# A change to a kernel

A Trainium2 kernel in Tile for eight cores. Each change is traced through the code before it is run; then its result is given, and at the end why.

## The reference

~~~python
import math
import jax, jax.numpy as jnp
from jax import lax
import numpy as np
D_MODEL = 1024
BATCH = 1
SEQ = 512
DEPTH = 2
MIX_WIDTH = D_MODEL
ATTN_HEADS = 8
ATTN_HEAD_DIM = 64
ATTN_DIM = ATTN_HEADS * ATTN_HEAD_DIM
CONV_DIM = D_MODEL // 4
CONV_WIDTH = 3
POOL_WINDOWS = (2, 4, 8, 16)
N_POOL_GROUPS = len(POOL_WINDOWS)
POOL_DIM = D_MODEL // 4
POOL_GD = POOL_DIM // N_POOL_GROUPS
D_FF = 2816
Q_BLOCK = 128
RMS_EPS = 1e-6
SPLIT_SIZES = (ATTN_DIM, ATTN_DIM, ATTN_DIM, CONV_DIM, CONV_DIM, CONV_DIM, POOL_DIM)
IN_PROJ_WIDTH = sum(SPLIT_SIZES)
SPLIT_POINTS = tuple(int(v) for v in np.cumsum(SPLIT_SIZES)[:-1])
kernel_name = "hybrid_sbattn_shortconv_pool_macaron"
def _rmsnorm(x, g):
    x32 = x.astype(jnp.float32)
    y = x32 * lax.rsqrt(jnp.mean(x32 * x32, axis=-1, keepdims=True) + RMS_EPS)
    return (y * g.astype(jnp.float32)).astype(x.dtype)
def _swiglu(h, w_gate, w_up, w_down):
    return (jax.nn.silu(h @ w_gate) * (h @ w_up)) @ w_down
def _stick_breaking_attention(q, k, v):
    B, S, H, dh = q.shape
    nb = S // Q_BLOCK
    scale = 1.0 / math.sqrt(dh)
    kh = k.transpose(0, 2, 1, 3)
    vh = v.transpose(0, 2, 1, 3)
    q_blocks = q.transpose(0, 2, 1, 3).reshape(B, H, nb, Q_BLOCK, dh).transpose(2, 0, 1, 3, 4)
    k_pos = jnp.arange(S)
    def block(args):
        q_blk, start = args
        q_pos = start + jnp.arange(Q_BLOCK)
        z = jnp.einsum('bhqd,bhkd->bhqk', q_blk, kh).astype(jnp.float32) * scale
        mask = k_pos[None, :] < q_pos[:, None]
        log_keep = jnp.where(mask, jax.nn.log_sigmoid(-z), 0.0)
        between = lax.cumsum(log_keep, axis=3, reverse=True) - log_keep
        a = jnp.where(mask, jnp.exp(jax.nn.log_sigmoid(z) + between), 0.0)
        return jnp.einsum('bhqk,bhkd->bhqd', a.astype(vh.dtype), vh)
    out = lax.map(block, (q_blocks, jnp.arange(nb) * Q_BLOCK))
    return out.transpose(1, 0, 3, 2, 4).reshape(B, S, H * dh)
def _short_conv(gate_b, gate_c, h, conv_w):
    S = h.shape[1]
    u = gate_c * h
    u_pad = jnp.pad(u, ((0, 0), (CONV_WIDTH - 1, 0), (0, 0)))
    y = conv_w[0] * u_pad[:, 0:S] + conv_w[1] * u_pad[:, 1:S + 1] + conv_w[2] * u_pad[:, 2:S + 2]
    return gate_b * y
def _multiscale_pool(p, pool_w, pool_scale):
    B, S, C = p.shape
    p32 = p.astype(jnp.float32).reshape(B, S, N_POOL_GROUPS, POOL_GD)
    cs0 = jnp.pad(jnp.cumsum(p32, axis=1), ((0, 0), (1, 0), (0, 0), (0, 0)))
    count_base = jnp.arange(1, S + 1, dtype=jnp.float32)
    outs = []
    for gi, w in enumerate(POOL_WINDOWS):
        lagged = jnp.pad(cs0[:, :S + 1 - w, gi], ((0, 0), (w - 1, 0), (0, 0)))
        mean = (cs0[:, 1:, gi] - lagged) / jnp.minimum(count_base, w)[None, :, None]
        outs.append(mean - p32[:, :, gi])
    d = jnp.stack(outs, axis=2).astype(p.dtype)
    y = jnp.einsum('bsgc,gcd->bsgd', d, pool_w).reshape(B, S, C)
    return y * pool_scale
def _mixer(h, w_in, conv_w, pool_w, pool_scale, w_out):
    B, S, _ = h.shape
    proj = h @ w_in
    q, k, v, gate_b, gate_c, conv_h, pool_in = jnp.split(proj, SPLIT_POINTS, axis=-1)
    q = q.reshape(B, S, ATTN_HEADS, ATTN_HEAD_DIM)
    k = k.reshape(B, S, ATTN_HEADS, ATTN_HEAD_DIM)
    v = v.reshape(B, S, ATTN_HEADS, ATTN_HEAD_DIM)
    attn = _stick_breaking_attention(q, k, v)
    conv = _short_conv(gate_b, gate_c, conv_h, conv_w)
    pool = _multiscale_pool(pool_in, pool_w, pool_scale)
    return jnp.concatenate([attn, conv, pool], axis=-1) @ w_out
def setup_float32(seed: int = 0) -> dict:
    key = jax.random.key(0)
    ks = jax.random.split(key, 11)
    f32 = jnp.float32
    x = jax.random.normal(ks[0], (BATCH, SEQ, D_MODEL), f32)
    norm_g = 1.0 + 0.05 * jax.random.normal(ks[1], (DEPTH, 6, D_MODEL), f32)
    ffn_w_gate = jax.random.normal(ks[2], (DEPTH, 2, D_MODEL, D_FF), f32) * D_MODEL ** -0.5
    ffn_w_up = jax.random.normal(ks[3], (DEPTH, 2, D_MODEL, D_FF), f32) * D_MODEL ** -0.5
    ffn_w_down = jax.random.normal(ks[4], (DEPTH, 2, D_FF, D_MODEL), f32) * D_FF ** -0.5
    w_in = jax.random.normal(ks[5], (DEPTH, D_MODEL, IN_PROJ_WIDTH), f32) * D_MODEL ** -0.5
    conv_w = jax.random.normal(ks[6], (DEPTH, CONV_WIDTH, CONV_DIM), f32) * CONV_WIDTH ** -0.5
    pool_w = jax.random.normal(ks[7], (DEPTH, N_POOL_GROUPS, POOL_GD, POOL_GD), f32) * POOL_GD ** -0.5
    pool_scale = 1.0 + 0.05 * jax.random.normal(ks[8], (DEPTH, POOL_DIM), f32)
    w_out = jax.random.normal(ks[9], (DEPTH, MIX_WIDTH, D_MODEL), f32) * MIX_WIDTH ** -0.5
    return {"x": x, "norm_g": norm_g, "ffn_w_gate": ffn_w_gate, "ffn_w_up": ffn_w_up,
            "ffn_w_down": ffn_w_down, "w_in": w_in, "conv_w": conv_w, "pool_w": pool_w,
            "pool_scale": pool_scale, "w_out": w_out}
def reference_float32(x, norm_g, ffn_w_gate, ffn_w_up, ffn_w_down, w_in, conv_w, pool_w, pool_scale, w_out):
    for l in range(DEPTH):
        g = norm_g[l]
        f = _swiglu(_rmsnorm(x, g[0]), ffn_w_gate[l, 0], ffn_w_up[l, 0], ffn_w_down[l, 0])
        x = x + 0.5 * _rmsnorm(f, g[1])
        m = _mixer(_rmsnorm(x, g[2]), w_in[l], conv_w[l], pool_w[l], pool_scale[l], w_out[l])
        x = x + _rmsnorm(m, g[3])
        f = _swiglu(_rmsnorm(x, g[4]), ffn_w_gate[l, 1], ffn_w_up[l, 1], ffn_w_down[l, 1])
        x = x + 0.5 * _rmsnorm(f, g[5])
    return x
_drawn_inputs = setup_float32
def setup_float32(seed=0):
    import zlib
    import numpy as np
    out = dict(_drawn_inputs(seed))
    spreads = {}
    factors = {}
    for name, (base, spread) in spreads.items():
        noise = np.random.default_rng([zlib.crc32(name.encode()), seed]).standard_normal(out[name].shape)
        drawn = base * np.exp(spread * noise) if base else spread * noise
        out[name] = __import__('jax').numpy.asarray(drawn.astype(out[name].dtype))
    for name, factor in factors.items():
        out[name] = (out[name] * factor).astype(out[name].dtype)
    return out
def setup_inputs():
    return {k: jnp.asarray(v).astype(jnp.bfloat16) for k, v in setup_float32(0).items()}
def reference(**inputs):
    out = reference_float32(**{k: v.astype(jnp.float32) for k, v in inputs.items()})
    return jax.tree.map(lambda v: v.astype(jnp.bfloat16), out)
~~~

## The kernel

This version passes the check below. Parts that the changes do not touch are left out, as marked.

~~~python
import numpy as np
import ml_dtypes
from concourse import mybir
import concourse.bass as bass
BF = mybir.dt.bfloat16
F32 = mybir.dt.float32
AF = mybir.ActivationFunctionType
ALU = mybir.AluOpType
GROUPS = [list(range(8))]
CORES = ("core_a", "core_b", "hbm")
D = 1024
SEQ = 512
EPS = 1e-6
RC = 128
NCH = SEQ // RC
F = RC // 8
FTS = (128, 128, 96)
NEG = -1.0e6
RS = 6.75
# ... lines 20 to 30 left out
def _tables():
# ... lines 32 to 34 left out
    ident = (s == q).astype(np.float32)
    ones = np.full((128, 128), RS / D, np.float32)
    mask = np.where(q < s, 0.0, NEG).astype(np.float32)
    common = np.concatenate([ident, ones, mask], 1).astype(bf)
    eps = np.zeros((128, 2, F), np.float64)
    for j, k2 in enumerate((4.0, 1.0)):
        eps[1:, j] = np.float64(bf(8 * k2 * EPS))
        eps[0, j] = D * k2 * EPS - eps[1:, j].sum(0)
    common = np.concatenate([common, eps.reshape(128, 2 * F).astype(bf)], 1)
    bands = []
    for w in (2, 4, 8, 16):
        inside = ((s <= q) & (s > q - w)).astype(np.float32)
        first = inside / np.minimum(q + 1, w) - ident
        diag = inside / w - ident
        prev = ((s - 128) > q - w).astype(np.float32) / w
        bands.append(np.stack([first, diag, prev], 1))
# ... lines 51 to 100 stand in the diff
        self.eng, self.cost, self.deps, self.fn = eng, cost, deps, fn
        self.alloc, self.free, self.ready = alloc, free, ready
# ... lines 103 to 109 stand in the diff
        deps = [d for d in deps if d is not None]
        op = Op(eng, cost, deps, fn, alloc, free, ready)
        for d in deps:
            d.users.append(op)
        op.marks = getattr(fn, '__name__', '') in ('sig', 'vcopy', 'ev', 'sq0', 'keep', 'atcopy')
        op.left, op.rank = len(deps), self.rank
        self.ops.append(op)
        return op
    def order(self):
        for op in reversed(self.ops):
            lat = {"AG": 1900, "RS": 3200}.get(op.eng, op.cost + 150)
            op.prio = lat + max([u.prio for u in op.users], default=0.0)
# ... lines 122 to 128 stand in the diff
            if op.free is not None:
                frees.setdefault(op.free, []).append(op)
        avail = [op for op in self.ops if op.left == 0]
        out = []
        while avail:
            can, sends = [], 1e12
            for op in [max(avail, key=lambda o: o.score)] if ORDER else avail:
                unit = {"AG": "POOL", "RS": "POOL", "LD": "DMA"}.get(op.eng, op.eng)
                t = op.ready
                for d in op.deps:
                    t = max(t, d.done + (self.SAME if d.eng == op.eng else self.LAG)[d.eng])
                if op.alloc:
                    tag = op.alloc[0]
                    took = held[tag]
                    if len(took) >= self.rings[tag]:
                        last = frees[took[-self.rings[tag]]]
                        if any(f.done is None for f in last):
                            continue
                        t = max(t, max(f.done for f in last) + 80)
                if op.eng in ("AG", "RS"):
                    sends = min(sends, t)
                if op.eng == "AG":
                    t = max(t, max(engine[unit] + 400, engine["DMA"]) + 320)
                else:
                    t = max(t, engine[unit])
                can.append((t, op))
            if any(op.eng != "LD" for _, op in can):
                can = [(t, op) for t, op in can if op.eng != "LD" or t + 300 < sends]
            assert can, "no operation can start"
            t0 = min(t for t, _ in can)
            t, op = max(((t, op) for t, op in can if t <= t0 + (40 if op.eng in ("PE", "DVE", "ACT") else 0)),
                        key=lambda z: z[1].score)
            avail.remove(op)
            if op.alloc:
                held[op.alloc[0]].append(op.alloc)
            if op.eng == "AG":
                engine["POOL"] = t + 60
                engine["DMA"] = max(t + 400, engine["DMA"]) + 728
                op.done = engine["DMA"] + 330
            elif op.eng == "RS":
                t += 100
                go = max(t + 400, engine["DMA"]) + 320
# ... lines 171 to 176 stand in the diff
                for p in out:
                    if p[1].eng == "ACT" and p[1].marks and p[1].done <= t - 1000:
                        op.gate = p[1]
            else:
                engine[op.eng] = op.done = t + op.cost
            op.t0 = t
            out.append((t, op))
            for u in op.users:
                u.left -= 1
                if u.left == 0:
                    avail.append(u)
        assert len(out) == len(self.ops)
        return [op for _, op in out]
def act(n):
    return 51 + 0.835 * n
def dve(n):
    return 69 + 1.04 * n
def mm(k, n=128):
    return k * n * 0.516
def kernel(tc, ins, outs):
# ... lines 197 to 203 left out
    def name(s):
        uid[0] += 1
        return f"{s}_{uid[0]}"
    def after(dma, ins_):
        if ins_ is not None:
# ... lines 209 to 211 left out
    with tc.sbuf_pool(name="wts", bufs=1) as wp, tc.sbuf_pool(name="acts", bufs=2) as ap, \
            tc.psum_pool(name="ps", bufs=1) as pp, \
            tc.manual_schedule(engines={mybir.EngineType.PE, mybir.EngineType.SP, mybir.EngineType.Pool,
# ... lines 215 to 218 left out
        common = wp.tile([128, 3 * 128 + 2 * F], BF, name="common")
        ident, ones, maskneg = (common[:, j * 128:(j + 1) * 128] for j in range(3))
        epsv = common[:, 384:384 + 2 * F].rearrange("p (a f) -> p a f", f=F)
# ... lines 222 to 226 left out
        def ffn_loads(l, i):
# ... lines 228 to 234 left out
            for w, src in ((wg, ins["ffn_w_gate"]), (wu, ins["ffn_w_up"])):
                v = src[l, i].rearrange("(t p) f -> p t f", p=128)
                for h in range(2):
                    r.append([(w[:, 4 * h:4 * h + 4, 0:352], v[:, 4 * h:4 * h + 4, :])])
            r.append([(wd[:, 0, :], ins["ffn_w_down"][l, i, 0:128, :])])
            r.append([(wd[:, 1, :], ins["ffn_w_down"][l, i, 128:256, :]),
                      (wd[0:96, 2, :], ins["ffn_w_down"][l, i, 256:352, :])])
            return r
        def mix_loads(l):
# ... lines 244 to 250 left out
            src = ins["w_in"][l].rearrange("(t p) c -> p t c", p=128)
# ... lines 252 to 265 left out
        warm = wp.tile([128, 1], F32, name="warm")
# ... lines 267 to 292 left out
        def bank(tag, dt=F32):
            return pp.tile([128, 512 if dt == F32 else 1024], dt, tag=tag, bufs=RINGS[tag], name=name(tag))
        RINGS = {"T": 6, "st": 1}
        plan = Plan(RINGS)
        add = plan.add
        I32 = mybir.dt.int32
        def rsq(y, mp, w, v, dep, free=None):
            n = dve(F)
            d = add("DVE", n, [dep], lambda: nc.vector.tensor_scalar(
                y().bitcast(I32), mp().bitcast(I32), -0.5, RMAGIC, ALU.mult, ALU.add))
            d = add("DVE", n, [d], lambda: nc.vector.tensor_tensor(w(), y(), y(), op=ALU.mult))
            d = add("DVE", n, [d], lambda: nc.vector.tensor_tensor(w(), w(), mp(), op=ALU.mult))
            d = add("DVE", n, [d], lambda: nc.vector.scalar_tensor_tensor(v(), w(), RB, w(), ALU.add, ALU.mult))
            return add("DVE", n, [d], lambda: nc.vector.scalar_tensor_tensor(y(), v(), RD, y(), ALU.add, ALU.mult), free=free)
# ... lines 307 to 311 left out
        gains = add("DVE", dve(96), [gains_ps], lambda: nc.vector.tensor_copy(
            g[:].rearrange("p a t -> p (a t)"), gains_t.ps[:, 0:96]), free=("T", "gains"))
        hT = {}
        arrive = {}
        xn = [wp.tile([128, D], BF, name=f"xn{b}") for b in range(4)]
        ssq = [wp.tile([128, 4], F32, name=f"ssq{b}") for b in range(4)]
        def first_norm(b, at):
# ... lines 319 to 329 left out
            d = add("DVE", 65, [da, dv], lambda: nc.vector.tensor_tensor(m(), m(), w(), op=ALU.add))
            d = add("DVE", 65, [d], lambda: nc.vector.tensor_scalar(m(), m(), RS / D, RS * EPS, ALU.mult, ALU.add))
# ... lines 332 to 334 left out
                halves.append(add("DVE", 230, [d], (lambda h: lambda: nc.vector.tensor_scalar(
                    xn[b][:, h * 512:(h + 1) * 512], xin[:, b, h * 512:(h + 1) * 512], r(), None, ALU.mult))(h)))
            hT[b] = (ap.tile([128, 8, RC], BF, tag=f"hT{b}", name=f"hTi{b}"), None)
            o_ = hT[b][0]
            ends = []
            for t0, t1, eng in ((0, 4, "DVE"), (4, 7, "ACT"), (7, 8, "DVE")):
                tp = {}
                def tr(t0=t0, t1=t1, tp=tp):
                    tp[0] = bank("T", BF)[:, 0:(t1 - t0) * 128].rearrange("p (j q) -> p j q", q=128)
                    for t in range(t0, t1):
                        nc.tensor.transpose(tp[0][:, t - t0, :], xn[b][:, t * 128:(t + 1) * 128], ident)
# ... lines 346 to 348 left out
                    ends.append(add("DVE", dve(128 * (t1 - t0)), [d, gains], (lambda t0, t1, tp: lambda: nc.vector.tensor_tensor(
                        o_[:, t0:t1, :], tp[0], g[:, 0, t0:t1].unsqueeze(2).to_broadcast([128, t1 - t0, 128]), op=ALU.mult))(t0, t1, tp), free=tag))
# ... lines 351 to 357 left out
        msall = wp.tile([128, NCH * F], F32, name="msall")
        ms = [msall[:, c * F:(c + 1) * F] for c in range(NCH)]
        xready, msready = {}, {}
        def residual():
            tmp = {}
            def tr():
                tmp["xp"] = xp = bank("T", BF)[:, 0:512].rearrange("p (j q) -> p j q", q=64)
                for t in range(8):
                    nc.tensor.transpose(xp[:, t, :], xown[:, t * 128:(t + 1) * 128], ident[0:64, 0:64])
            def xcopy():
                return nc.scalar.copy(xall[:].rearrange("p c t f -> p t c f"), tmp["xp"].rearrange("p t (c f) -> p t c f", f=F))
            def sq():
                tmp["xsq"] = wp.tile([128, 8, 64], BF, name="xsq")
                return nc.scalar.activation(tmp["xsq"][:], tmp["xp"], AF.Square)
            def stat():
                tmp["s0p"] = s0p = bank("st")[:, 0:64]
                for t in range(8):
                    nc.tensor.matmul(s0p, ones, tmp["xsq"][:, t, :], start=(t == 0), stop=(t == 7))
            d = add("PE", 500, [], tr, alloc=("T", "xp"), ready=10000)
            s = add("ACT", act(512), [d], sq, free=("T", "xp"))
            d = add("ACT", act(512), [d], xcopy, free=("T", "xp"))
            s = add("PE", 300, [s], stat, alloc=("st", "s0p"))
            s = add("DVE", dve(64), [s], lambda: nc.vector.tensor_scalar(
                msall[:], tmp["s0p"], RS * EPS, None, ALU.add), free=("st", "s0p"))
            for c in range(NCH):
                xready[c], msready[c] = d, s
        prep = {}
        def mix_prep(l, at, fed):
# ... lines 386 to 390 left out
            tmp = {}
            def tr():
                tmp["t"] = t = bank("T", BF)
                nc.tensor.transpose(t[0:64, 0:32], pw[:], ident[0:32, 0:32])
            def fold(h):
                def fn():
                    tmp[h] = u = bank("T")
                    nc.tensor.matmul(u[64:96, :], pwT[:], wpo[:, h * 512:(h + 1) * 512], start=True, stop=True)
                return fn
            d0 = add("DVE", 70, fed, lambda: nc.vector.tensor_copy(pscf[:], psc[:]), ready=at)
            d1 = add("DVE", 70, fed, lambda: nc.vector.tensor_copy(cw[64:96, :], cwr[64:96, :]), ready=at)
            ds = [add("DVE", 80, [d1], (lambda j: lambda: nc.vector.tensor_scalar(
                dg[64:96, j, :], ident[64:96, 64:96], cw[64:96, j:j + 1], None, ALU.mult))(j)) for j in range(3)]
            t = add("PE", 60, fed, tr, alloc=("T", f"pwT{l}"), ready=at)
            t = add("DVE", 100, [t, d0], lambda: nc.vector.tensor_scalar(
                pwT[:], tmp["t"][0:64, 0:32], pscf[:], None, ALU.mult), free=("T", f"pwT{l}"))
            es = []
            for h in range(2):
                m = add("PE", 260, [t], fold(h), alloc=("T", f"wpf{l}{h}"))
                es.append(add("ACT", act(512), [m], (lambda h: lambda: nc.scalar.copy(
                    wo[64:96, h * 512:(h + 1) * 512], tmp[h][64:96, :]))(h), free=("T", f"wpf{l}{h}")))
            prep[l] = (win, wo, dg, ds, es)
        def hk(c, k):
            a, ft = hT[c]
            if ft is None:
                return a[:, k, :].rearrange("p (r f) -> p r f", f=F)
            return a[:].rearrange("p r (f t) -> p t r f", t=8)[:, k] if ft else a[:].rearrange("p r (t f) -> p t r f", t=8)[:, k]
        def hkb(c, k):
            a, ft = hT[c]
            assert ft
            return a[:].rearrange("p r (f t) -> p t (r f)", t=8)[:, k]
        def v3(a):
            return a.rearrange("p (r f) -> p r f", f=F)
        def bc_t(a):
            return a.unsqueeze(1).to_broadcast([128, 8, F])
        def bc_g(n):
# ... lines 427 to 448 stand in the diff
            t = {}
            late = 5600 if (l, i) == (0, 0) else 0
            def gate(ft):
                def fn():
                    if ft == 0:
                        t["g"] = bank("T")[:, 0:3 * RC].rearrange("p (a r) -> p a r", r=RC)
                    for k in range(8):
                        nc.tensor.matmul(v3(t["g"][:, ft, :]), wg[:, k, ft * 128:ft * 128 + 128], hk(c, k),
                                         start=(k == 0), stop=(k == 7))
                return fn
            def up(ft):
                def fn():
                    if ft != 1:
                        t["u", ft] = bank("T")
                    u = t["u", ft // 2 * 2][:, ft % 2 * RC:(ft % 2 + 1) * RC]
# ... lines 464 to 467 left out
            def sig():
                t["sg"] = ap.tile([128, 3, RC], F32, tag=f"sg{c}", bufs=1, name=name("sg"))
                return nc.scalar.activation(t["sg"][:], t["g"], AF.Sigmoid)
            def silu():
                nc.vector.tensor_tensor(t["sg"][:], t["sg"][:], t["g"], op=ALU.mult)
            def mul(a, b):
                def fn():
                    if a == 0:
                        t["h"] = ap.tile([128, 3, RC], BF, tag=f"h{c}", bufs=1, name=name("h"))
                    u = t["u", a][:, 0:(b - a) * RC].rearrange("p (a r) -> p a r", r=RC)
                    nc.vector.tensor_tensor(t["h"][:, a:b], t["sg"][:, a:b], u, op=ALU.mult)
                return fn
            d = arrive[c]
# ... lines 481 to 486 stand in the diff
            for ft in range(3):
                d = [add("PE", mm(8), d, up(ft), alloc=("T", (key, f"u{ft}")) if ft != 1 else None, ready=late and 8500)]
                us += d
            m0 = add("DVE", dve(256), [s, us[1]], mul(0, 2), free=("T", (key, "u0")))
            m1 = add("DVE", dve(128), [m0, us[2]], mul(2, 3), free=("T", (key, "u2")))
            return project_out(key, c, late and 11700, lambda: [(wd[0:m, k, :], t["h"][0:m, k, :]) for k, m in enumerate(FTS)], [m0, m1] + loaded.get(("f", l, i), [])[16:])
        keys = {}
        def mixer(l, c):
            key = ("m", l, c)
            win, wo, dg, dg_ops, wo_ops = prep[l]
            t = {}
            n = RC * (c + 1)
# ... lines 499 to 502 left out
            def qk():
                t["qk"] = ps = bank("T")[:, 0:RC]
                for k in range(8):
                    nc.tensor.matmul(v3(ps), win[:, k, 0:128], hk(c, k), start=(k == 0), stop=(k == 7))
            def qcopy():
                t["q"] = ap.tile([64, RC], BF, tag=f"qT{c}", bufs=1, name=name("qT"))
                nc.scalar.copy(t["q"][:], t["qk"][0:64, :])
            def kcopy():
                nc.scalar.copy(kt[:, c * RC:n], t["qk"][64:128, :])
            def pv():
                t["pv"] = ps = bank("T")[:, 0:RC]
                for k in range(8):
                    nc.tensor.matmul(v3(ps[0:96, :]), win[:, k, 224:320], hk(c, k), start=(k == 0), stop=(k == 7))
            def pvcopy():
                t["vT"] = ap.tile([128, RC], BF, tag=f"vT{c}", bufs=1, name=name("vT"))
                nc.scalar.copy(t["vT"][0:96, :], t["pv"][0:96, :])
            def vtr():
                t["vt"] = ps = bank("T", BF)[:, 0:96]
                nc.tensor.transpose(ps, t["vT"][0:96, :], ident[0:96, 0:96])
            def vcopy():
                return nc.scalar.copy(vt[:], t["vt"])
            def cv():
                t["cv"] = ps = bank("T")[:, 0:RC]
                for k in range(8):
                    nc.tensor.matmul(v3(ps[0:96, :]), win[:, k, 128:224], hk(c, k), start=(k == 0), stop=(k == 7))
            def hcopy():
                t["cb"] = ap.tile([128, RC], F32, tag=f"cb{c}", bufs=1, name=name("cb"))
                nc.scalar.copy(t["cb"][64:128, :], t["cv"][0:64, :])
            def umul():
                nc.vector.tensor_tensor(ub[c][64:96, 2:2 + RC], t["cb"][64:96, :], t["cv"][64:96, :], op=ALU.mult)
            def halo():
                nc.vector.tensor_copy(ub[c + 1][64:96, 0:2], ub[c][64:96, RC:RC + 2])
            def conv():
                t["y"] = ps = bank("T")[:, 0:RC]
                for j in range(3):
                    nc.tensor.matmul(ps[96:128, :], dg[64:96, j, :], ub[c][64:96, j:j + RC], start=(j == 0), stop=(j == 2))
            def cout():
                nc.vector.tensor_tensor(t["mix"][96:128, :], t["y"][96:128, :], t["cb"][96:128, :], op=ALU.mult)
            def z():
                t["z"] = ps = bank("T")
                nc.tensor.matmul(ps[:, 0:n], t["q"][:], kt[:, 0:n], start=True, stop=False)
                nc.tensor.matmul(ps[:, c * RC:n], ident, maskneg, start=False, stop=True)
            def keep():
                t["keep"] = ap.tile([128, n], F32, tag=f"keep{c}", bufs=1, name=name("keep"))
                return nc.scalar.activation(t["keep"][:], t["z"][:, 0:n], AF.Sigmoid, scale=-0.125)
            def sig():
                t["sig"] = ap.tile([128, n], F32, tag=f"sig{c}", bufs=1, name=name("sig"))
                nc.scalar.activation(t["sig"][:], t["z"][:, 0:n], AF.Sigmoid, scale=0.125)
# ... lines 551 to 604 left out
            return project_out(key, c, 0, lambda: [(wo, t["mix"][:])], [o_m, o_p, o_c] + wo_ops)
        def exchange(closed, key, c, gpost, gpre, coef, ft):
# ... lines 607 to 609 left out
            nst = 1 if gpre is None else 3
            def a2a():
                src = srct["src"]
                t["rc"] = rc = ap.tile([128, 8, 8 * F], BF, tag=f"rc{c}", bufs=1, name=name("rc"))
                with tc.collective(replica_groups=GROUPS, shared_outs=[rc[:]], sems=1, stream=f"c{c}") as cc:
                    (recv,) = cc.sems
                    inc = cc.remote_dma_broadcast_einops(
                        rc[:], src[:].rearrange("p r t f -> p r (t f)"), remote_sem=recv, rearrange="R P S E -> S P R E")
                    cc.wait_inc(recv, inc, acquire=[rc[:]], acquire_for_writing=[src[:]])
            def rs():
                src = srct["src"]
                t["redt"] = red = ap.tile([128, 8, F], BF, tag=f"rd{c}", bufs=1, name=name("red"))
                with tc.collective(replica_groups=GROUPS, shared_outs=[red[:]], shared_ins=[src[:]], sems=1, stream=f"c{c}") as cc:
                    (recv,) = cc.sems
                    inc = cc.remote_dma_broadcast_einops(
                        red[:].rearrange("p t f -> p (t f)"), src[:].rearrange("p r t f -> p r (t f)"), remote_sem=recv,
                        reduce="R p S e -> S p e", op=ALU.add)
                    cc.wait_inc(recv, inc, acquire=[red[:]], acquire_for_writing=[src[:]])
                t["red"] = red[:]
            def reduce():
                ps = bank("T")
                for r in range(8):
                    nc.tensor.matmul(ps[:, 0:8 * F], ident, t["rc"][:, r, :], start=(r == 0), stop=(r == 7))
                t["red"] = ps[:, 0:8 * F].rearrange("p (t f) -> p t f", f=F)
            def sq0():
                t["pr"] = ap.tile([128, 3, 8, F], BF, tag=f"pr{c}", bufs=1, name=name("pr"))
                return nc.scalar.activation(t["pr"][:, 0], t["red"], AF.Square, scale=1.0 / coef)
            def fgm():
                t["fg"] = ap.tile([128, 8, F], F32, tag=f"fg{c}", bufs=1, name=name("fg"))
# ... lines 639 to 643 left out
            def stat():
                t["st"] = bank("st")[:, 0:3 * F].rearrange("p (j f) -> p j f", f=F)
                t["sm"] = ap.tile([128, 8, F], F32, tag=f"sm{c}", bufs=1, name=name("sm"))
                for k in range(8):
                    nc.tensor.matmul(t["st"][:, 0:nst, :], ones, t["pr"][:, 0:nst, k, :], start=(k == 0), stop=False)
                nc.tensor.matmul(t["st"][:, 0, :], ones, epsv[:, 0 if coef == 0.5 else 1, :], start=False, stop=True)
            def sm(j):
                return lambda: t["sm"][:, j, :]
            r1, w1, v1, r2, w2, v2, a2 = (sm(j) for j in range(7))
            def m1():
                return t["st"][:, 0, :]
            st = ("st", (key, "st"))
            if key in BY_DMA:
                o_rs = add("RS", 60, src_ops, rs)
                o_0 = add("ACT", act(128), [o_rs], sq0)
                o_fg = add("DVE", dve(128), [o_rs, gains], fgm)
            else:
                tag = ("T", (key, "red"))
                o_rs = add("AG", 60, src_ops, a2a)
                o_rs = add("PE", mm(8), [o_rs], reduce, alloc=tag)
                o_0 = add("ACT", act(128), [o_rs], sq0, free=tag)
                o_fg = add("DVE", dve(128), [o_rs, gains, o_0], fgm, free=tag)
            prods = [o_0]
            if gpre is not None:
                prods.append(add("ACT", act(128), [o_fg, o_0], sq2))
                prods.append(add("DVE", dve(128), [o_fg, o_0, xready[c]], cross))
            o_st = add("PE", 260, prods, stat, alloc=st)
            n = dve(F)
            def new_hn():
# ... lines 673 to 684 stand in the diff
                    a2(), t["st"][:, 2, :], RS, a2(), ALU.mult, ALU.mult))
                o_a = add("DVE", n, [o_a, msready[c]], lambda: nc.vector.tensor_tensor(a2(), a2(), m2[:], op=ALU.add))
                o_w = add("DVE", n, [o_r1, o_st], lambda: nc.vector.scalar_tensor_tensor(
                    w2(), t["st"][:, 1, :], 2.0, r1(), ALU.mult, ALU.mult), free=st)
                o_w = add("DVE", n, [o_w, o_a], lambda: nc.vector.tensor_tensor(m2[:], a2(), w2(), op=ALU.add))
                msready[c] = o_w
                o_r2 = rsq(r2, lambda: m2[:], w2, v2, o_w)
                o_x = add("DVE", dve(128), [o_s, xready[c]], lambda: nc.vector.tensor_tensor(xr[:], xr[:], t["fg"][:], op=ALU.add))
                xready[c] = o_x
                o_xg = add("DVE", dve(128), [o_x], lambda: nc.vector.tensor_tensor(t["fg"][:], xr[:], bc_g(gpre), op=ALU.mult))
                o_hn = add("DVE", dve(128), [o_xg, o_r2], lambda: nc.vector.tensor_tensor(
                    new_hn(), t["fg"][:], bc_t(r2()), op=ALU.mult))
            def ag():
                nxt = ap.tile([128, 8, 8 * F], BF, tag=f"hT{c}", name=name("hT"))
                with tc.collective(replica_groups=GROUPS, shared_outs=[nxt[:]], sems=1, stream=f"c{c}") as cc:
                    (recv,) = cc.sems
                    inc = cc.remote_dma_broadcast_einops(nxt[:], t["hn"][:], remote_sem=recv, repeat="R p e -> S p R e")
                    cc.wait_inc(recv, inc, acquire=[nxt[:]])
# ... lines 703 to 723 stand in the diff
                                       (9.5, ("f", 1, 0), ffn_loads(1, 0)), (13.5, ("m", 1), mix_loads(1)),
                                       (18.5, ("f", 1, 1), ffn_loads(1, 1))):
            loaded[key] = []
            small = []
            for j, p in enumerate(pieces):
                if key[0] == "f" and j < 4:
                    o, i_ = p[0]
                    small += [(270, [(o[:, q:q + 1, :], i_[:, q:q + 1, :])]) for q in range(4)]
                elif key[0] == "f":
                    small += [(370, [(o[:, q:q + 512], i_[:, q:q + 512])]) for o, i_ in p for q in (0, 512)]
                elif j < 7:
# ... lines 735 to 738 left out
            for cost, p in small:
                loaded[key].append(add("LD", cost, [], (lambda p: lambda gate: load(p, gate))(p), ready=at))
                at += spacing
# ... lines 742 to 749 left out
        d = add("DVE", 65, [], lambda: nc.vector.memset(hello[:], 0.0), ready=7600)
        add("AG", 60, [d], greeting)
        for b, at in enumerate((2850, 6300, 9300, 12500)):
            plan.rank = b + 1
            first_norm(b, at)
# ... lines 755 to 757 left out
        for l in range(2):
            for c in range(NCH):
# ... lines 760 to 763 left out
            for c in range(NCH):
                plan.rank += 1
                exchange(mixer(l, c), (l, 1, c), c, l * 6 + 3, l * 6 + 4, 1.0, False)
            for c in range(NCH):
                plan.rank += 1
                exchange(ffn(l, 1, c), (l, 2, c), c, l * 6 + 5, 6 if l == 0 else None, 0.5, l == 1)
        for c in range(NCH):
# ... lines 771 to 774 left out
        idle = pp.tile([128, 512], F32, tag="idle", bufs=1, name="idle")
# ... lines 776 to 781 left out
        for op in plan.order():
            if op.eng == "PE":
                gap = op.done - op.cost - pe_free
                if gap > 250:
                    keep_warm(gap - 100, 0.83 if pe_free < 7000 else 0.53)
                pe_free = op.done
            if op.eng == "LD":
                op.fn(op.gate.inst if op.gate is not None else None)
            else:
                op.inst = op.fn()
~~~

## The check

Each version is built for the chip and then run in the instruction-level simulator with its race detector on. The run must end, and the outputs must be finite and agree with the reference within bounds. A version can fail by a data race, a semaphore race, a deadlock, NaN or inf, wrong values, a read of memory that it has not written, or a refusal by the build. The simulator fills memory that was never written with NaN and refuses most reads of bytes that still belong to an earlier tile. Tile gives a tile its slot at its first write; tiles of one tag take their slots in the order in which the code first writes them, while other ready work may be reordered; a deadlock over slots is found when the kernel is built. The race detector takes semaphore waits and drains, with what follows from them, as order. Queue order serves between TensorE's matmuls and transposes, except in the row-tile case below; on another engine it does not order a compute instruction's write after an earlier compute instruction's read, whatever the distance. It also counts as data races, when nothing orders them, two engines on one PSUM bank and 32-partition quadrant, reads included; two matmuls from different row tiles of one tiling mode into one bank and quadrant; and two Pool instructions in which different Q7 cores both read or both write the same 16 partitions, the cores being counted from each operand's start partition. A wait on an engine's compute instruction covers its earlier compute instructions. Most reads of SBUF or PSUM bytes last written under another tensor's name are refused, padding included.

## Change 1, to the kernel above

~~~diff
--- before.py
+++ after.py
@@ -51,50 +51,50 @@
     bands = np.stack(bands, 0).repeat(2, 0).astype(bf)
     return common, bands
 ORDER = [int(i) for i in """
-108 109 110 111 112 113 0 114 115 1 116 117 118 119 125 121 120 127 126 123 128 124 122 106 129 130 189 107 131 132
-190 133 134 191 135 137 146 147 194 192 195 136 148 149 144 193 196 150 145 140 151 197 138 143 152 198 184 2 142 153
-139 141 3 199 165 4 154 166 5 201 186 156 6 167 200 155 7 229 168 202 169 8 170 157 185 171 163 172 203 230 158 159
-164 231 173 161 174 162 234 175 232 235 160 233 236 10 237 11 204 269 205 13 238 15 206 270 207 14 16 208 18 239 209
-20 215 21 210 216 9 211 241 19 212 240 213 12 218 214 17 176 225 242 24 187 226 25 271 177 243 274 188 272 217 219 275
-273 276 220 277 354 178 221 349 278 182 222 355 180 281 223 350 31 181 183 224 179 30 353 245 244 26 227 279 352 246
-247 282 351 228 309 280 310 283 311 248 312 314 249 255 250 315 313 256 316 251 257 252 317 360 35 253 318 34 258 284
-254 356 29 259 361 319 285 362 27 260 357 265 36 261 287 28 286 266 363 33 321 320 262 23 263 374 264 22 267 375 288
-376 322 358 268 289 377 368 290 359 295 323 291 378 296 292 364 369 297 379 293 370 414 298 365 294 371 299 305 366
-372 416 300 367 306 422 415 301 373 302 382 380 303 423 417 383 304 32 381 307 418 325 324 428 424 308 386 327 326 419
-384 430 429 328 387 420 425 426 329 42 385 431 468 64 330 427 421 331 388 335 432 332 469 434 336 333 470 337 476 338
-433 334 435 339 345 436 477 340 471 346 437 341 478 472 482 342 479 343 440 344 473 438 484 483 41 474 480 441 40 347
-389 390 439 481 348 392 391 485 475 442 393 488 400 486 394 489 401 522 395 487 402 396 397 526 398 524 403 523 399
-490 404 410 527 525 405 491 411 528 406 530 49 535 407 38 444 408 492 443 52 409 536 494 537 48 53 495 47 445 39 493
-412 446 538 531 413 447 529 496 541 448 532 539 449 542 454 533 450 540 455 451 575 456 452 534 453 543 457 464 458
-576 544 465 459 547 460 461 545 37 548 462 577 463 498 56 497 466 580 546 500 467 499 581 578 549 501 579 582 502 508
-615 503 583 509 616 504 584 510 505 617 506 511 507 620 512 50 618 518 513 55 551 587 550 514 57 519 552 553 51 515 46
-585 619 588 61 516 58 517 554 44 520 586 621 555 561 521 556 622 562 589 557 623 558 563 624 559 560 627 564 571 565
-572 625 566 628 567 568 569 655 626 570 573 656 574 591 590 629 657 593 592 594 658 660 601 595 602 661 596 659 662
-597 603 663 695 598 664 599 696 604 600 63 605 611 630 665 43 606 631 45 607 612 62 632 633 667 54 608 666 609 60 610
-68 634 613 668 697 635 614 641 636 700 642 669 637 698 643 638 701 639 699 702 644 640 703 735 645 651 736 704 652 646
-707 647 648 59 649 671 670 82 737 650 708 673 78 653 705 67 672 738 654 674 739 706 740 681 675 741 682 709 676 683
-677 742 678 743 679 775 680 684 776 744 691 685 747 692 686 687 688 70 745 689 76 710 711 748 69 690 713 83 71 693 712
-777 746 694 714 778 780 749 715 721 716 781 779 717 782 722 718 723 783 815 719 784 724 816 720 725 731 785 726 732 74
-727 75 751 750 81 787 728 752 753 786 80 729 730 65 733 817 788 734 754 818 820 789 761 755 821 819 756 822 762 757
-823 758 855 763 824 759 856 764 760 765 827 771 766 772 73 767 77 791 790 825 79 768 793 792 828 66 769 72 770 794 773
-86 826 857 801 795 774 802 860 796 829 803 858 797 798 861 799 859 862 804 800 805 900 863 914 811 806 906 864 915 812
-895 867 807 916 907 808 901 908 90 809 917 896 87 810 830 831 865 868 89 813 897 898 833 832 814 904 899 866 834 918
-905 835 841 909 869 836 902 919 920 842 837 910 843 921 838 922 903 960 839 923 911 844 840 968 845 961 851 962 846
-924 852 912 963 969 847 925 913 964 848 970 85 974 849 97 871 870 972 975 850 88 971 873 926 872 928 94 853 965 927
-973 874 929 976 966 854 930 967 875 932 881 931 980 977 882 933 876 105 978 883 877 1014 91 981 878 879 979 934 884
-1018 880 1016 885 1015 891 982 886 892 1017 1019 983 887 1020 888 1022 1028 889 890 984 1021 893 1029 986 1030 985
-1034 987 894 936 1031 935 1023 988 937 938 1035 1024 1032 939 1025 1033 1026 940 946 1068 941 1027 947 942 1036 948
-943 1070 1072 1069 944 1037 949 945 1071 950 1073 956 92 951 1038 96 990 989 1040 1081 952 84 957 1074 953 1076 95 992
-991 954 99 1041 1083 993 93 1039 98 102 1075 1077 955 1042 994 1082 1087 1000 958 1001 1088 995 1084 1002 996 1085
-1078 997 998 1079 1086 1003 999 1004 1080 1010 1089 1005 959 1043 1044 1006 1011 1090 1045 1007 1046 1091 1008 1093
-1009 1092 100 1047 1012 1121 1094 1054 1013 1048 1122 1055 1049 1056 1050 1095 1051 1123 1052 1057 1053 1126 1058 1124
-1064 1059 1147 1065 1060 1125 1148 1061 1149 1062 1063 1066 1152 1150 1067 1097 1153 1096 1151 1098 1154 1099 1155 103
-1127 101 1156 1128 104 1129 1100 1130 1173 1101 1107 1102 1174 1108 1103 1109 1104 1105 1175 1106 1110 1178 1117 1176
-1111 1118 1157 1112 1113 1177 1159 1114 1158 1115 1116 1119 1133 1160 1120 1131 1161 1134 1179 1132 1180 1181 1135
-1200 1182 1185 1163 1162 1183 1186 1164 1184 1201 1165 1166 1202 1167 1168 1136 1137 1187 1205 1169 1203 1170 1138
-1171 1206 1204 1139 1207 1172 1140 1208 1188 1141 1209 1142 1143 1210 1189 1144 1190 1145 1212 1211 1146 1191 1213
-1231 1192 1233 1193 1232 1194 1227 1214 1234 1229 1228 1195 1230 1196 1215 1197 1198 1216 1199 1218 1217 1219 1220
-1221 1222 1235 1223 1237 1224 1236 1225 1238 1226 1241 1239 1242 1240
+109 108 110 111 112 113 0 114 115 1 116 117 118 119 121 120 125 127 126 124 128 123 122 106 129 130 189 107 131 132
+190 133 134 191 135 136 146 137 194 147 192 138 140 148 193 144 195 141 145 142 149 184 139 143 196 2 197 185 150 3
+229 186 151 198 4 152 166 230 165 5 199 153 6 154 167 155 7 156 201 8 168 200 169 9 170 171 157 10 202 172 231 173 11
+175 158 234 203 232 235 174 233 236 237 159 238 163 176 162 164 241 160 177 161 16 204 12 205 269 20 242 17 207 270 15
+206 21 208 14 239 19 215 209 22 216 210 18 211 271 212 240 13 213 24 274 214 272 218 243 225 275 226 273 276 277 178
+182 187 179 278 183 354 181 281 188 180 350 349 217 351 352 219 28 353 355 309 220 29 244 245 282 221 30 310 247 27
+222 246 32 223 279 224 25 227 228 248 280 311 249 255 250 314 256 283 251 312 257 252 253 315 313 316 258 254 259 317
+364 265 318 360 260 365 266 319 261 40 262 361 362 263 34 284 285 264 42 321 286 287 267 320 26 288 268 322 363 295
+368 289 374 296 290 323 297 375 291 366 356 376 369 367 358 292 370 357 414 293 377 359 298 380 294 372 299 371 305
+415 422 381 300 373 416 306 378 301 417 423 302 379 418 36 303 428 424 39 304 325 324 382 307 429 35 426 327 326 430
+419 383 308 328 420 386 427 421 431 384 387 434 329 425 432 335 33 435 330 41 385 336 331 468 337 332 23 433 333 476
+388 338 469 334 470 339 436 345 340 477 471 346 437 341 472 478 482 342 479 343 438 473 344 440 484 483 480 441 474
+347 37 475 439 485 488 390 389 348 489 486 481 442 392 391 487 393 394 490 400 522 395 401 491 396 402 397 494 398 523
+403 492 399 524 495 530 404 410 405 493 525 411 406 57 407 531 526 443 444 496 535 408 532 409 446 445 533 412 527 537
+536 447 528 529 541 454 542 538 455 448 497 498 539 413 449 456 499 500 540 450 534 451 452 31 543 457 453 38 575 458
+464 43 544 459 63 465 545 460 49 547 461 546 576 55 462 463 46 548 466 577 467 501 549 578 580 502 508 503 581 579 504
+582 509 583 615 510 505 584 506 616 511 507 512 585 518 513 48 519 64 550 514 551 587 515 58 553 552 586 516 50 517 53
+520 554 588 617 521 561 555 620 562 556 589 618 563 557 558 621 559 619 622 564 560 623 655 571 624 656 572 565 627
+566 567 44 568 76 590 591 625 47 569 628 593 52 570 62 573 592 657 626 574 594 658 660 629 595 601 596 659 661 602 662
+597 603 598 663 695 599 664 604 600 696 605 611 606 665 612 51 607 608 61 630 631 667 609 45 633 666 610 54 613 632 56
+697 668 614 634 698 700 669 635 641 636 699 701 642 702 637 643 638 703 735 639 704 640 736 644 651 645 705 652 646 75
+647 78 648 670 671 737 59 649 706 673 60 650 707 672 653 66 738 654 674 739 708 740 675 681 676 741 709 682 677 683
+678 742 679 743 775 680 744 691 776 684 692 685 747 686 687 688 72 689 777 73 710 711 748 69 690 713 745 70 693 77 712
+778 714 694 779 746 780 715 721 781 749 716 722 717 723 782 718 783 815 719 724 784 725 816 720 726 731 787 727 732
+728 729 65 785 730 71 750 751 788 67 733 753 817 752 734 786 754 818 820 789 755 761 756 819 821 757 822 762 823 855
+758 763 824 759 856 760 764 771 827 765 81 772 790 791 83 68 766 793 857 792 74 828 767 80 768 860 769 82 858 770 79
+861 773 859 794 774 825 863 795 801 796 862 802 797 826 803 84 798 799 99 910 864 829 804 800 906 895 911 896 805 811
+867 898 897 812 908 907 806 899 807 865 808 868 809 810 813 909 866 914 831 830 814 900 912 920 869 915 901 833 832
+922 904 921 913 834 916 905 923 926 902 835 841 960 927 836 917 842 903 837 843 838 924 964 839 961 962 844 840 925
+845 918 851 965 928 846 963 852 88 929 847 919 968 89 870 848 871 974 91 932 849 873 87 975 930 850 976 90 933 966 86
+872 97 853 967 977 969 874 931 854 980 970 881 978 981 875 972 971 934 882 979 876 883 877 973 982 878 879 1014 983
+880 884 984 891 885 1015 986 892 1016 985 886 1022 887 888 987 1017 889 890 94 1018 1023 893 1028 988 936 1024 935
+1019 1030 1026 1029 1020 937 1021 1025 938 1034 1031 939 1035 1027 940 1032 946 941 947 1033 942 948 894 943 990 989
+944 1036 949 991 992 950 1037 945 993 951 85 956 1038 952 92 1068 994 957 1039 96 953 1000 98 954 1040 995 1069 1001
+93 955 1076 1070 996 1002 95 958 1041 997 1071 998 1077 959 1003 1042 1072 999 1081 1078 1004 1010 1079 1005 1073 1083
+1082 1074 1121 1075 1087 1006 1122 1080 1088 1084 1123 1007 1011 1085 102 1008 1124 1009 1126 1044 105 1086 1012 1125
+1127 1043 1013 1045 1046 1089 1129 1128 1090 1047 101 1130 1091 103 1048 1093 1054 1092 1049 100 1149 1055 1050 1056
+104 1051 1094 1052 1150 1053 1057 1151 1064 1095 1058 1065 1154 1059 1152 1060 1061 1155 1062 1153 1156 1063 1157 1131
+1066 1158 1133 1096 1097 1067 1132 1099 1098 1161 1134 1100 1135 1162 1177 1107 1101 1108 1178 1102 1109 1103 1104
+1179 1105 1110 1106 1182 1111 1180 1117 1112 1183 1118 1113 1181 1184 1136 1114 1137 1138 1115 1185 1159 1116 1139
+1186 1140 1119 1189 1141 1160 1142 1120 1143 1144 1187 1163 1145 1190 1146 1206 1188 1207 1147 1208 1211 1209 1212
+1148 1164 1165 1229 1210 1213 1214 1166 1215 1191 1237 1167 1218 1168 1169 1222 1170 1219 1171 1216 1172 1223 1220
+1173 1217 1192 1221 1174 1224 1193 1175 1194 1195 1196 1197 1198 1176 1225 1199 1200 1201 1226 1202 1227 1228 1203
+1238 1230 1204 1231 1232 1233 1234 1235 1205 1236 1239 1240
 """.split()]
 class Op:
     def __init__(self, eng, cost, deps, fn, alloc, free, ready):
@@ -103,7 +103,7 @@
         self.users, self.left, self.prio, self.done, self.inst, self.gate = [], 0, 0.0, None, None, None
 class Plan:
     SAME = {"PE": 0, "ACT": 130, "DVE": 127, "POOL": 130}
-    LAG = {"PE": 197, "ACT": 200, "DVE": 180, "AG": 0, "RS": 0, "LD": 0, "POOL": 200}
+    LAG = {"PE": 197, "ACT": 200, "DVE": 180, "AG": 0, "RS": 0, "LD": 0, "POOL": 200, "OUT": 0}
     def __init__(self, rings):
         self.ops, self.rings, self.rank = [], rings, 0
     def add(self, eng, cost, deps, fn, alloc=None, free=None, ready=0):
@@ -122,7 +122,7 @@
         place = {id(self.ops[i]): -j for j, i in enumerate(ORDER)}
         for op in self.ops:
             op.score = place[id(op)] if ORDER else op.prio - 1e6 * op.rank
-        engine = {"PE": 0.0, "ACT": 0.0, "DVE": 0.0, "POOL": 0.0, "DMA": 0.0}
+        engine = {"PE": 0.0, "ACT": 0.0, "DVE": 0.0, "POOL": 0.0, "DMA": 0.0, "OUT": 0.0}
         held = {t: [] for t in self.rings}
         frees = {}
         for op in self.ops:
@@ -171,6 +171,9 @@
                 engine["POOL"] = go + 60
                 engine["DMA"] = max(go + 400, engine["DMA"]) + 1456
                 op.done = engine["DMA"] + 330
+            elif op.eng == "OUT":
+                engine["OUT"] = t + 60
+                engine["DMA"] = op.done = max(t + 900, engine["DMA"]) + 760
             elif op.eng == "LD":
                 engine["DMA"] = t + op.cost
                 op.done = t + op.cost + 2500
@@ -427,22 +430,24 @@
             return g[:, n, :].unsqueeze(2).to_broadcast([128, 8, F])
         def project_out(key, c, at, parts, deps):
             tmp, ends = {}, []
-            for t0 in (0, 4):
+            wide = 2 if key == ("f", 1, 1, NCH - 1) else 4
+            for t0 in range(0, 8, wide):
                 def dn(t0=t0):
                     if "src" not in tmp:
                         tmp["src"] = ap.tile([128, 8, 8, F], BF, tag=f"src{c}", bufs=1, name=name("src"))
-                    tmp[t0] = ps = bank("T")[:].rearrange("p (t r) -> p t r", r=RC)
+                    tmp[t0] = ps = bank("T")[:, 0:wide * RC].rearrange("p (t r) -> p t r", r=RC)
                     ws = parts()
-                    for j in range(4):
+                    for j in range(wide):
                         for k, (w, r) in enumerate(ws):
                             nc.tensor.matmul(ps[:, j, :], w[:, (t0 + j) * 128:(t0 + j + 1) * 128], r,
                                              start=(k == 0), stop=(k == len(ws) - 1))
                 def ev(t0=t0):
-                    o = tmp["src"][:, :, t0:t0 + 4, :].rearrange("p r t f -> p t r f")
-                    return nc.scalar.copy(o, tmp[t0][:].rearrange("p t (r f) -> p t r f", f=F))
-                d = add("PE", mm(4 * (3 if key[0] == "f" else 1)), deps, dn, alloc=("T", (key, t0)), ready=at)
-                ends.append(add("ACT", act(512), [d], ev, free=("T", (key, t0))))
+                    o = tmp["src"][:, :, t0:t0 + wide, :].rearrange("p r t f -> p t r f")
+                    return nc.scalar.copy(o, tmp[t0].rearrange("p t (r f) -> p t r f", f=F))
+                d = add("PE", mm(wide * (3 if key[0] == "f" else 1)), deps, dn, alloc=("T", (key, t0)), ready=at)
+                ends.append(add("ACT", act(wide * RC), [d], ev, free=("T", (key, t0))))
             return tmp, ends
+        sigmoids = []
         def ffn(l, i, c):
             key = ("f", l, i, c)
             wg, wu, wd = W["f", l, i]
@@ -481,6 +486,7 @@
             for ft in range(3):
                 d = [add("PE", mm(8), d + loaded.get(("f", l, i), [])[0:8], gate(ft), alloc=("T", (key, "g")) if ft == 0 else None, ready=late)]
             s = add("ACT", act(384), d, sig)
+            sigmoids.append(s)
             s = add("DVE", dve(384), [s], silu, free=("T", (key, "g")))
             us = []
             d = arrive[c] + d + loaded.get(("f", l, i), [])[8:16]
@@ -673,12 +679,25 @@
                 t["hn"] = ap.tile([128, 8 * F], BF, tag=f"hn{c}", bufs=1, name=name("hn"))
                 a = t["hn"][:]
                 return a.rearrange("p (f t) -> p t f", t=8) if ft else a.rearrange("p (t f) -> p t f", t=8)
-            o_r1 = rsq(r1, m1, w1, v1, o_st, free=st if gpre is None else None)
+            if key == (1, 2, NCH - 1):
+                d = add("ACT", 1300, sigmoids, lambda: nc.scalar.activation(warm[:], warm[:], AF.Sqrt))
+                d = add("ACT", act(F), [o_st, d], lambda: nc.scalar.activation(w1(), m1(), AF.Sqrt), free=st)
+                o_r1 = add("DVE", 169, [d], lambda: nc.vector.reciprocal(r1(), w1()))
+            else:
+                o_r1 = rsq(r1, m1, w1, v1, o_st, free=st if gpre is None else None)
             o_s = add("DVE", dve(128), [o_r1], lambda: nc.vector.tensor_tensor(
                 t["fg"][:], t["fg"][:], bc_t(r1()), op=ALU.mult))
             if gpre is None:
                 o_hn = add("DVE", dve(128), [o_s, xready[c]], lambda: nc.vector.tensor_tensor(
                     new_hn(), xr[:], t["fg"][:], op=ALU.add))
+                def turn():
+                    t["tp"] = bank("T", BF)[:, 0:128]
+                    nc.tensor.transpose(t["tp"], t["hn"][:], ident)
+                def turned():
+                    t["hn"] = ap.tile([128, 128], BF, tag=f"hr{c}", bufs=1, name=name("hr"))
+                    nc.scalar.copy(t["hn"][:], t["tp"])
+                o_hn = add("PE", 66, [o_hn], turn, alloc=("T", (key, "tp")))
+                o_hn = add("ACT", act(128), [o_hn], turned, free=("T", (key, "tp")))
             else:
                 o_a = add("DVE", 169, [o_st], lambda: nc.vector.reciprocal(a2(), m1()))
                 o_a = add("DVE", n, [o_a, o_st], lambda: nc.vector.scalar_tensor_tensor(
@@ -703,21 +722,8 @@
                 hT[c] = (nxt, ft)
             arrive[c] = [add("AG", 60, [o_hn], ag)]
         def final(c):
-            t = {}
-            for h in range(2):
-                def tr(h=h):
-                    t[h] = bank("T", BF)[:, 0:512].rearrange("p (k q) -> p k q", q=128)
-                    for k in range(4):
-                        nc.tensor.transpose(t[h][:, k, :], hkb(c, 4 * h + k), ident)
-                def ev(h=h):
-                    t["o", h] = o = ap.tile([128, 4, 128], BF, tag=f"fo{c}{h}", bufs=1, name=name("fo"))
-                    if h == 0:
-                        nc.scalar.copy(o[:], t[h])
-                    else:
-                        nc.vector.tensor_copy(o[:], t[h])
-                    nc.sync.dma_start(out=out[0, c * RC:(c + 1) * RC, h * 512:(h + 1) * 512], in_=o[:].rearrange("p t q -> p (t q)"))
-                d = add("PE", mm(4), arrive[c], tr, alloc=("T", f"fin{c}{h}"))
-                add("DVE" if h else "ACT", dve(512) if h else act(512), [d], ev, free=("T", f"fin{c}{h}"))
+            add("OUT", 0, arrive[c], lambda: nc.sync.dma_start(
+                out=out[0, c * RC:(c + 1) * RC, :].rearrange("(r f) (t q) -> (f t) r q", f=F, q=128), in_=hT[c][0][:]))
         loaded = {}
         at, spacing = 11800, 400
         for plan.rank, key, pieces in ((1.5, ("m", 0), mix_loads(0)), (5.5, ("f", 0, 1), ffn_loads(0, 1)),
~~~

### Trace

1. The diff, hunk by hunk.
 - `ORDER`: a new permutation.
 - `LAG` and `engine`: a new "OUT" unit, with its timing branch in `order`. Model only.
 - `project_out`: `wide` is 2 for key `("f",1,1,3)` and 4 otherwise. Touches tag "T", tile `src`, and evacuation widths.
 - `ffn`: each sigmoid op is appended to `sigmoids`.
 - `exchange`: for key `(1,2,3)`, `rsq` becomes an ACT Sqrt plus a DVE reciprocal. Touches `warm`, `w1`, `r1` and the `st` bank.
 - `exchange` with `gpre is None`: adds a PE transpose and an ACT copy into a new tag `hr{c}`.
 - `final`: transposes and copies go; one SP DMA reads `hT[c][0]` and writes `out`.

2. Does `ORDER` match the number of ops? The four-way split in one `project_out` adds two PE and two ACT ops: +4. `turn` and `turned` over four chunks: +8. `rsq` has five adds and its replacement three: -2. `final` had four adds per chunk and has one: -12. The net is -2. The old list reaches index 1242 (1243 ops), and the new one reaches 1240 (1241 ops). The counts agree.

3. Could the plan stop on its ring assertion? Every new "T" allocation has a matching free: `(key,0)`, `(key,2)`, `(key,4)`, `(key,6)` are freed by their `ev`, and `(key,"tp")` by `turned`. The `st` allocation of key `(1,2,3)` is freed by the second Sqrt op, the only reader of `st` on that branch. No allocation lacks a free, so `frees[...]` finds its key. Whether the whole permutation runs without a stall was not replayed; the printed adds give no reason for one.

4. `project_out` with `wide` 2. Trips are t0 = 0, 2, 4, 6. Each takes `bank("T")[:, 0:256]`, viewed [128, 2, 128]. Matmuls j = 0, 1 read weight columns `(t0+j)*128`; the last trip covers t = 6, 7, columns 768 to 1023. `ev` writes `src[:, :, t0:t0+2, :]`, so the four trips cover t = 0..7 with no gap. Each group opens with `start=(k == 0)` and closes before the next in the same bank, so a cleared bit cannot harm a finished column. `ends` now has four ACT ops. `wide` is local to one call, so closures see the right value. For `wide` 4 the shapes are as before. This hunk holds.

5. The turned send. `new_hn` with `ft` true writes `hn[p, f*8+t]`, with 16 f and 8 t, so 128 columns. `turn` does `nc.tensor.transpose(t["tp"], t["hn"][:], ident)`: bf16 in, bf16 out into 128 unit-step columns. `tp` then holds [(f t), p]. `turned` rebinds `t["hn"]` to an `hr{c}` tile and copies all 128×128. It runs after `turn` by its dependency, so `turn` sees the old tile. `ag` reads `t["hn"]` after `turned`. Each `hr{c}` is written once, so no reuse can overtake the send. ScalarE may read bf16 from PSUM and write SBUF.

6. Does the store put elements in the right place? `nxt` is [128, 8, 128], now indexed [(f t), r, q]. Before, row r*16+f and column t*128+q were rebuilt by transposes. Now `"(r f) (t q) -> (f t) r q"` gives address (r*16+f)*1024 + t*128 + q. Since 8 × 128 = 1024, f and t merge into one step of 128 with count 128; r steps 16384; q steps 1. First: partition 0, r 0 is row 0, columns 0..127. Middle: partition 13 (f 1, t 5), r 3 is row 49, column 640. Last: partition 127, r 7 is row 127, column 896. All agree. The SBUF side has its partitions in dim 0. The DMA depends on `arrive[c]`, whose `cc.wait_inc(... acquire=[nxt[:]])` covers arrival, and `hT[c]` is set when `ag` is emitted, before the lambda runs.

7. The Sqrt table op reads `warm` in place after all sigmoids. Who writes `warm` first is in left-out lines, so nothing is settled there; its result feeds no output. The second Sqrt reads `m1()`, which is `st[:, 0, :]`, after `o_st`. PE has finished with that bank, and only ACT touches it then. The reciprocal is DVE on SBUF fp32. The operands are legal.

8. Does `1/sqrt(m1)` equal what `rsq` returned? `ones` is filled with `RS / D`, RS = 6.75. The statistic is therefore RS times the mean of (red/coef)², and `epsv` sums to D*k2*EPS per column, giving RS*k2*EPS. So m1 = 6.75 × M, where M is the mean plus epsilon. The scale needed by `fg` is 1/sqrt(M) = sqrt(6.75/m1).

9. Did `rsq` include that factor? Its constants are partly left out, but callers fix it. On the other branch `a2` is 1/m1, then `a2 = st[2] * RS * a2`. It is added to `m2`, beside `st[1] * 2.0 * r1`. For `m2` to be the RS-scaled mean square of x + r1·fg, the coefficient of `st[2]` must be r1². Hence r1² = RS/m1. `first_norm` agrees: it forms `RS / D`, `RS * EPS` on the raw sum, the same scaling. The polynomial form also fits: `y*(w*w + RB*w + RD)` has no leading 3/8, so its gain is near 8/3, close to sqrt(6.75) = 2.598.

10. The new lines are `activation(w1(), m1(), AF.Sqrt)` and `reciprocal(r1(), w1())`. Per the Trainium skill's ScalarE page, ACTIVATE computes func(scale*in + bias); no scale is given here and no later line multiplies by RS. With M = 4, m1 = 27, w1 = 5.196, r1 = 0.192, where 0.5 is needed. The result is short by 2.598 for chunk 3 alone. `fg` is multiplied by this r1 and added to `xr`, so rows 384 to 511 get about 0.38 of the last 0.5·rmsnorm(f). An entry near 0.5 becomes 0.19, an error near 0.3 against residual values of order 2 (variance about 1 plus 1.5 per layer). That is far above bf16 rounding, on a quarter of the rows.

11. Weighing. The new layout, store, split and dependencies hold on the printed lines. The one fault met on every schedule is the missing sqrt(RS) in the last chunk's norm: finite, no NaN since m1 is positive. The forecast is wrong values in the last 128 rows; what could overturn it is only the left-out constants of `rsq`, which the `a2` line pins.

Verdict before the run: it gives wrong values (chance of passing: 6 in 100).

### Result

The version gave wrong values.

~~~text
AssertionError: relative error 7.718448e-02 > 2e-2
assert 0.07718448043325134 < 0.02
~~~

## Trying a fix

Step 10 found it: the square root lacks the factor `RS`. Half of 0.615 missing on a quarter of the rows gives 0.154 root mean square, and over a residual of about 2 that is 0.077, the reported 7.718448e-02. The bound is 2e-2.

~~~diff
--- before.py
+++ after.py
@@ -682,5 +682,5 @@
             if key == (1, 2, NCH - 1):
                 d = add("ACT", 1300, sigmoids, lambda: nc.scalar.activation(warm[:], warm[:], AF.Sqrt))
-                d = add("ACT", act(F), [o_st, d], lambda: nc.scalar.activation(w1(), m1(), AF.Sqrt), free=st)
+                d = add("ACT", act(F), [o_st, d], lambda: nc.scalar.activation(w1(), m1(), AF.Sqrt, scale=1.0 / RS), free=st)
                 o_r1 = add("DVE", 169, [d], lambda: nc.vector.reciprocal(r1(), w1()))
             else:
~~~

With `scale=1.0 / RS` the root is taken of m1/6.75 = M, and the reciprocal gives 1/sqrt(M), as `rsq` did. The number of operations, the tiles and the dependencies stay, so the order and the space hold. The size of the reported error is fully explained by this factor, which leaves little room for a second wrong value. A race would probably have been reported in the first run. Chance of passing: 95 in 100.

The patched version passed the check.

The run confirms that the missing factor was the whole of the fault that the check could see; the patched version was not run on a chip. The patch cures it and gives up no part of the change: it adds no operation, wait or tile. The four-way split, the turned send and the direct store passed only together, so none of them is proven alone. No other printed line has the slip: the `warm` root feeds no output.

## Why change 1 failed

When a statistic carries a constant factor, that factor must be taken out before the inverse root, or its square root must be multiplied back in afterwards. The rule comes from the code's own scaling: `ones` and `epsv` put 6.75 into `m1()`, and the `scale` of an ACTIVATE acts before its function (the Trainium skill, ScalarE page), so `scale=1.0 / RS` takes it out. Before the change `rsq` did this on every branch. A chip would compute the same short factor and give the same wrong rows (not run).

The trace in hindsight. Steps 8 to 10 decided it, and they hold, as do the 1241 operations of step 2 and the addresses of step 6. Step 9 had to infer what the unseen constants of `rsq` do, but the printed `a2` line fixes the factor, and the passing run of the one-line patch confirms it. Step 3 did not replay the permutation and step 7 left the first write of `warm` open; the patched version keeps both unchanged, which settles them for the check.

To carry over. When a private rsqrt routine is replaced by a library Sqrt and reciprocal, work out which constant scale the statistic carries and whether the old routine's coefficients removed it.
